# A change to a kernel

A Trainium2 kernel in raw Bass. Each change is traced through the code before it is run; then its result is given, and at the end why.

## The inputs

From the reference program:

~~~python
D_MODEL = 1024
BATCH = 1
SEQ = 512
DEPTH = 2
DEC_BATCH = 8
DEC_SEQ = 8
PAST_LEN = 4096
PAGE_SIZE = 128
EXPAND = 2
D_MIX = EXPAND * D_MODEL
HEAD_DIM = 64
H_A = D_MIX // (2 * HEAD_DIM)
H_B = D_MIX // (2 * HEAD_DIM)
H_KV_B = 2
R_B = H_B // H_KV_B
A_PATTERNS = ((128, 1), (512, 4), (2048, 16))
A_WINDOW = 2048
CMP_BLOCK = 32
CMP_HIDDEN = 128
SLC_BLOCK = 64
SLC_TOPN = 16
SLC_QBLOCK = 64
WIN_B = 512
WIN_QBLOCK = 128
C_DK = 128
C_DV = 128
H_C = D_MIX // C_DK
C_CHUNK = 64
N_EVEN = (DEPTH + 1) // 2
N_ODD = DEPTH // 2
ALPHA = (2 * DEPTH) ** 0.25
BETA = (8 * DEPTH) ** -0.25
SCALE = HEAD_DIM ** -0.5
LN_EPS = 1e-5
RMS_EPS = 1e-6
NEG = -1e30
FORCE = 1e4
AB_SIZES = (H_A * HEAD_DIM,) * 4 + (H_B * HEAD_DIM,) + (H_KV_B * HEAD_DIM,) * 6 + (H_B * HEAD_DIM, 3 * H_B)
AB_COLS = sum(AB_SIZES)
AB_OFFSETS = tuple(int(o) for o in np.cumsum(AB_SIZES)[:-1])
AB_VALUE_SLOTS = (2, 6, 8, 10)
kernel_name = 'hybrid_dilated_nsa_hgrn2_step'
~~~

The reference program's inputs, by name, type and shape:

~~~text
x_prompt: float32 [1, 512, 1024]
x_sample: float32 [8, 8, 1024]
cache_a_k: float32 [1, 8, 2048, 16, 64]
cache_a_v: float32 [1, 8, 2048, 16, 64]
cache_b_cmp_k: float32 [1, 320, 128, 2, 64]
cache_b_cmp_v: float32 [1, 320, 128, 2, 64]
cache_b_slc_k: float32 [1, 320, 128, 2, 64]
cache_b_slc_v: float32 [1, 320, 128, 2, 64]
cache_b_win_k: float32 [1, 8, 512, 2, 64]
cache_b_win_v: float32 [1, 8, 512, 2, 64]
state_c: float32 [1, 8, 16, 128, 128]
page_table: int32 [8, 32]
w_in_ab: float32 [1, 1024, 6960]
w_out_ab: float32 [1, 2048, 1024]
cmp_pe_k: float32 [1, 32, 64]
cmp_w1_k: float32 [1, 2048, 128]
cmp_w2_k: float32 [1, 128, 64]
cmp_pe_v: float32 [1, 32, 64]
cmp_w1_v: float32 [1, 2048, 128]
cmp_w2_v: float32 [1, 128, 64]
w_in_c: float32 [1, 1024, 8192]
c_norm_g: float32 [1, 2048]
w_out_c: float32 [1, 2048, 1024]
lb_param: float32 [2, 2048]
ln_g: float32 [2, 1024]
ln_b: float32 [2, 1024]
~~~

## The kernel

This version passes the check below. Parts that the changes do not touch are left out, as marked.

~~~python
from contextlib import ExitStack
import numpy as np
import concourse.bass as bass
from concourse import mybir
ALU = mybir.AluOpType
ACT = mybir.ActivationFunctionType
AX_X = mybir.AxisListType.X
F32 = mybir.dt.float32
I32 = mybir.dt.int32
U32 = mybir.dt.uint32
P = 128
D_MODEL = 1024
KD = D_MODEL // P
SEQ = 512
NB = 8
NT = 8
TS = NB * NT
TOK = SEQ + TS
TILES = SEQ // P
HD = 64
HA = 16
HB = 16
KVB = 2
RB = HB // KVB
# ... lines 25 to 28 left out
CB = 32
NBLK = PAST // CB
PBLK = SEQ // CB
NSEL = PAST // 64 + 1
CHID = 128
# ... lines 34 to 46 left out
    def __init__(self, eng, sem, start=0):
        self.eng, self.sem, self.start, self.steps = eng, sem, start, 0
# ... lines 49 to 53 left out
    kept, last = None, None
# ... lines 55 to 62 left out
        Space.last = self
        return self.stack.__exit__(*a)
    def clear_last(self, sp):
        for sem in Space.last.sems:
            sp.sem_clear(sem)
    def sb(self, name, shape, dt=F32):
        return self.stack.enter_context(self.nc.sbuf_tensor(f"{self.tag}_{name}", shape, dt))
    def bank(self, name, shape=(P, 512)):
        return self.stack.enter_context(self.nc.psum_tensor(f"{self.tag}_{name}", list(shape), F32))
    def sem(self, name):
        self.sems.append(self.sem_stack.enter_context(self.nc.semaphore(f"{self.tag}_{name}")))
        return self.sems[-1]
    def pool_dma_sem(self, name):
        return Space.kept.enter_context(self.nc.semaphore(f"{self.tag}_{name}"))
def turn_tokens(nc, rows, xT, ident, ident_in, page_loads, page_rows, ahead):
    with Space(nc, "t0") as s:
        x = s.sb("x", [P, TILES + 1, D_MODEL])
        turned = [s.bank(f"turned{b}", (P, 4, P)) for b in range(4)]
        x_ready = [s.sem(f"x_ready{m}") for m in range(TILES + 1)]
        turn_done, copied, ident_ready, pages_ready = (s.sem(n) for n in ("turn_done", "copied", "ident_ready", "pages_ready"))
# ... lines 83 to 120 left out
AB_UNITS = ([("b", KC, 408, 0, 0), ("b", KC + 408, 360, 0, 1)] + [("k", KA + 512 * i, 512, 0, i) for i in range(2)]
# ... lines 122 to 133 left out
def project_ab(nc, xT, main, main_in, w_in, z, qT, gT, kv, kv_b, sgl, cmp_weights, pe_bias, pTc, vd, zs, ident, d, moved):
    NU, HALF = len(AB_UNITS), SEQ // 2
    N_ROWS = sum(u[0] in "bk" for u in AB_UNITS)
# ... lines 137 to 160 left out
    stored = [Space.kept.enter_context(nc.semaphore(f"pab_stored{u}")) for u in range(2)]
# ... lines 162 to 167 left out
    with Space(nc, "pab") as s:
# ... lines 169 to 172 left out
        NCHUNK, HG = CB * HD // P, P // PBLK
        w1 = gT[0][:, 0:4, :].rearrange("p a (b n) -> p (a b) n", n=CHID)
        xc = gT[0][:, 4:8, :].rearrange("p a c -> p (a c)")[:, 0:2 * NCHUNK * (KVB * PBLK + 1)].rearrange("p (u k n) -> p u k n", u=2, k=NCHUNK)
        sc = gT[1][:, 0:2, :].rearrange("p a (b h n) -> p (a b) h n", b=2, h=HB)
        w2 = s.sb("second", [CHID, 3, HD])
# ... lines 178 to 184 left out
        turned, blocks_read, hid_done, h_ready, hid_read, m_done, kc_ready, vc_ready = (
            s.sem(n) for n in ("turned", "blocks_read", "hid_done", "h_ready", "hid_read", "m_done", "kc_ready", "vc_ready"))
# ... lines 187 to 191 left out
        def weights_in(engine, u):
            group = [x for x in range(u + 1) if (x >= N_ROWS) == (u >= N_ROWS) and x % 2 == u % 2]
            sem = slot_in[u % 2] if u >= N_ROWS else (main_in, other_in)[u % 2]
            engine.wait_ge(sem, 16 * sum(len(ab_loads(w_in, AB_UNITS[x], buffer(x)[0])) for x in group))
        with nc.Block() as block:
# ... lines 197 to 213 left out
            def _(pe):
# ... lines 215 to 281 left out
                def rows(u):
# ... lines 283 to 476 left out
            def _(pool):
                def load_first(u):
                    wa = cmp_weights[u][1]
# ... lines 480 to 482 left out
                for u in range(NU):
# ... lines 484 to 495 left out
                    if u == 0:
                        load_first(0)
                        for v, (pe, wa, wb) in enumerate(cmp_weights):
                            pool.dma_start(xc[:, v, :, KVB * PBLK:], pe.rearrange("e (k c) d -> (e c d) k", c=2).unsqueeze(2),
                                           allow_slow_non_contiguous=True).then_inc(cw_in, 16)
                            for side in range(2 - v):
                                pool.dma_start(w2[:, 2 * v + side, :], wb.rearrange("e h d -> (e h) d")).then_inc(cw_in, 16)
# ... lines 503 to 516 left out
        for c, width, sample, rows in samples:
# ... lines 518 to 520 left out
    def all_published(engine):
        engine.wait_ge(published, 16 * n_published)
    def rows_stored(engine):
        for u in (NU - 2, NU - 1):
            engine.wait_ge(stored[u % 2], z_count[u])
    return finish, all_published, rows_stored
class Norm:
# ... lines 528 to 534 left out
        self.bias = s.sb("bias", [P, D_MODEL])
# ... lines 536 to 538 left out
    def load(self, sp):
        sp.dma_start(self.gain[:, :], self.gain_row.broadcast_to([P, D_MODEL])).then_inc(self.gain_ready, 16)
        sp.dma_start(self.bias[:, :], self.bias_row.broadcast_to([P, D_MODEL])).then_inc(self.gain_ready, 16)
# ... lines 542 to 544 left out
        for half in range(2):
# ... lines 546 to 559 left out
def attend_prompt(nc, qT, gT, kv, kv_b, sgl, pTc, vd, ident, bias_p, out, finish, ahead):
    UNITS = [("A", p, p) for p in range(8)] + [(kind, r, 8 + r) for r in range(RB) for kind in "SW"]
    NU, NJ = len(UNITS), TILES * len(UNITS)
# ... lines 563 to 565 left out
    with Space(nc, "ap") as s:
        bias = [s.sb(f"bias{u}", [P, 2, SEQ]) for u in range(2)]
        kT_a = [s.sb(f"kTa{u}", [P, SEQ]) for u in range(2)]
        kT_b = {"S": s.sb("kTs", [P, SEQ]), "W": s.sb("kTw", [P, SEQ])}
# ... lines 570 to 573 left out
        bT = [s.bank(f"bT{h}") for h in range(2)]
# ... lines 575 to 601 left out
        with nc.Block() as block:
            @block.sync
            def _(sp):
# ... lines 605 to 607 left out
                for grp in range(16):
                    if grp >= 2:
                        sp.wait_ge(s_read, 8 * (grp - 1 if grp - 2 < 8 else 8 + 2 * (grp - 9)))
                    sp.dma_start(bias[grp % 2][:, :, :], bias_p[grp]).then_inc(bias_in[grp % 2], 16)
# ... lines 612 to 691 left out
            def _(act):
                for i in STEPS:
                    if 0 <= i - LAG < NJ:
# ... lines 695 to 699 left out
                        nc.scalar.copy(half_of(j, 0), bT[0][:, 0:cols].rearrange("p (b q) -> p b q", q=HD)).then_inc(t_read[0], 1)
# ... lines 701 to 708 left out
                    if ku is not None:
# ... lines 710 to 712 left out
                        nc.scalar.copy(keys_of(ku)[:, :], bT[0][:, :]).then_inc(t_read[0], 1)
# ... lines 714 to 716 left out
            def _(dve):
                for i in STEPS:
# ... lines 719 to 737 left out
                    if 0 <= i - LAG < NJ:
# ... lines 739 to 743 left out
                        nc.vector.tensor_copy(half_of(j, 1), bT[1][:, 0:cols].rearrange("p (b q) -> p b q", q=HD)).then_inc(t_read[1], 1)
# ... lines 745 to 771 left out
def merge(nc, h, z, o_a, o_cmp, o_slc, o_win, x_prompt, x_sample, w_out, ln_g, ln_b, x1, x1T, ident, arena, ahead_in, rows_stored, loads, next_weights, kept_rows, kept_in):
    n, rows = TS, slice(SEQ, TOK)
    with Space(nc, "mab") as s:
# ... lines 775 to 784 left out
        acc_s, turned = s.bank("acc_s"), [s.bank(f"turned{b}", (P, 4, P)) for b in range(3)]
        w_in = [s.sem(f"w_in{k}") for k in range(16)]
# ... lines 787 to 792 left out
        with nc.Block() as block:
            @block.sync
            def _(sp):
                for k in range(16):
                    if MERGE_W <= k < 8:
                        sp.dma_start(w[k], w_rows[k * P:(k + 1) * P, :]).then_inc(w_in[k], 16)
                    if k >= 8:
                        for g in range(KVB):
                            r = 1024 + 512 * g + 64 * (k - 8)
                            sp.dma_start(w[k][64 * g:64 * g + 64, :], w_rows[r:r + 64, :]).then_inc(w_in[k], 16)
                    if k >= MERGE_H:
                        sp.dma_start(hT[k], h[k]).then_inc(w_in[k], 16)
                    if k == 3:
# ... lines 806 to 809 left out
                        sp.dma_start(gl[:, :, :].rearrange("p a b -> p (a b)"), z[rows, GL:GL + 48]).then_inc(in_ready, 16)
# ... lines 811 to 826 left out
            def _(act):
# ... lines 828 to 830 left out
                for b in range(4):
                    act.wait_ge(turn_done, b + 1)
                    nc.scalar.copy(hs[:, 4 * b:4 * b + 4, :], turned[b % 3][:, :, 0:n]).then_inc(turn_copied, 1)
                def turn_in(i):
                    m = ORDER[i]
                    k = P if m < TILES else n
                    for half in range(2):
                        f = 4 + 2 * i + half
                        act.wait_ge(turn_done, f + 1)
                        nc.scalar.copy(x1T[:, 4 * half:4 * half + 4, m * P:m * P + k], turned[f % 3][:, :, 0:k]).then_inc(turn_copied, 1)
# ... lines 841 to 843 left out
                nc.scalar.copy(y2[:, :], acc_s[n:P, :]).then_inc(y2_ready, 1)
# ... lines 845 to 857 left out
            def _(dve):
# ... lines 859 to 871 left out
                for i, m in enumerate(ORDER):
# ... lines 873 to 878 left out
                    nc.vector.tensor_tensor(x1[0:k, m, :], norm.r[0:k, :], norm.bias[0:k, :], ALU.add).then_inc(normed, 1)
                    dve.wait_ge(normed, i + 1)
            @block.tensor
            def _(pe):
# ... lines 883 to 905 left out
                for k in range(16):
                    if k >= MERGE_H:
                        pe.wait_ge(w_in[k], 16 * ((0 if k < MERGE_W else 1 if k < 8 else 2) + 1))
# ... lines 909 to 945 left out
def attend_sample_a(nc, z, cache_k, cache_v, o, on, ident, consts, arena, ring_in, new_in_ring, next_rows, idx, spare_in):
    NP, NF, NK, RING = HA // 2, 5, 10, 13
    KEYS = NK * P + NT
    QUAD = 4 * NT
    (kc, kl), (vc, vl) = cache_parts(cache_k), cache_parts(cache_v)
    with Space(nc, "sa") as s:
# ... lines 952 to 957 left out
        kT_new = s.sb("kT_new", [P, NP, TS])
# ... lines 959 to 961 left out
        bias, own = s.sb("bias", [P, KEYS]), s.sb("own", [P, 4, HD])
        nmax3, nmax, den, rden = s.sb("nmax3", [P, 3]), s.sb("nmax", [P, 1]), s.sb("den", [P, 1]), s.sb("rden", [P, 1])
        wide = s.sb("wide", [P, 4, HD])
        bT = [s.bank(f"bT{w}") for w in range(4)]
# ... lines 966 to 968 left out
        new_in, copied = ([s.sem(f"{n}{u}") for u in range(2)] for n in ("new_in", "copied"))
        stored = [s.pool_dma_sem(f"stored{u}") for u in range(2)]
        bias_ready, zeroed, turned, scored, s_read, max_ready, exp_done = (
            s.sem(n) for n in ("bias_ready", "zeroed", "turned", "scored", "s_read", "max_ready", "exp_done"))
# ... lines 973 to 977 left out
        def freed(engine, at):
            b, n = parts[at]
            if n < NF:
                engine.wait_ge(turned, key_fill(b, n, 3) + 1)
            else:
                engine.wait_ge(weighed, NF * b + n - NF + 1)
# ... lines 984 to 987 left out
        def copies(n, e):
            return (n - e) // 2 + 1
        with nc.Block() as block:
            @block.sync
            def _(sp):
# ... lines 993 to 1007 left out
                sp.dma_start(bias[:, :], consts["bias_a_s"]).then_inc(bias_ready, 16)
# ... lines 1009 to 1024 left out
            def _(pool):
                for u in range(2):
                    for i in (2 + 2 * u, 3 + 2 * u):
                        freed(pool, max(at for at in range(len(parts)) if at % RING == i))
                    pool.indirect_dma_start(spare[u][:, :], None,
                                            next_rows[u].rearrange("e n (s c) g d -> (e n s) (c g d)", c=CB),
                                            bass.IndirectOffsetOnAxis(ap=idx[:, 0:1], axis=0)).then_inc(spare_in[u], 16)
            @block.tensor
            def _(pe):
                def bank_free(n):
                    if n >= 4:
                        pe.wait_ge(copied[n % 2], copies(n - 4, n % 2))
                    return bT[n % 4]
# ... lines 1038 to 1048 left out
                def scores(b, f):
                    for e in range(2):
                        pe.wait_ge(copied[e], copies(key_fill(b, f, 3), e))
                    if b >= 1 and f % 2 == 0:
                        pe.wait_ge(s_read, 3 * (b - 1) + f // 2 + 1)
                    for half in range(2):
                        for c in range(4):
                            j, rows = 2 * c + half, slice(QUAD * c, QUAD * (c + 1))
                            last = nc.tensor.matmul(bS[f // 2][rows, 2 * P * (f % 2):2 * P * (f % 2 + 1)], q_own[:, b, j, :],
                                                    kT[(NF * b + f) % 3][:, j, :], start=(half == 0), stop=(half == 1))
                    if f == NF - 1:
                        for half in range(2):
                            for c in range(4):
                                j, rows = 2 * c + half, slice(QUAD * c, QUAD * (c + 1))
                                last = nc.tensor.matmul(bS[2][rows, 2 * P:2 * P + NT], q_own[:, b, j, :],
                                                        kT_new[:, j, b * NT:(b + 1) * NT], start=(half == 0), stop=(half == 1))
# ... lines 1065 to 1074 left out
                def weigh(b):
                    for e in range(2):
                        pe.wait_ge(copied[e], copies(weight_fill(b, 2), e))
# ... lines 1078 to 1080 left out
                    for c in range(4):
                        rows, cols = slice(QUAD * c, QUAD * (c + 1)), slice(4 * HD * c, 4 * HD * (c + 1))
                        nc.tensor.matmul(bO[rows, 0:4 * HD], pT_new[:, rows], v_new[b % 2][:, cols], start=True, stop=False)
                    for f in range(NF):
                        at = place[b, NF + f]
                        pe.wait_ge(slot_in[at % RING], 16 * (at // RING) + 16)
                        for t in range(2):
                            for c in range(4):
                                rows, cols = slice(QUAD * c, QUAD * (c + 1)), slice(4 * HD * c, 4 * HD * (c + 1))
                                last = nc.tensor.matmul(bO[rows, 0:4 * HD], pT[:, 2 * f + t, rows], ring[at % RING][:, t, cols],
# ... lines 1091 to 1093 left out
                for n, x in enumerate((k_new, q)):
                    for j in range(NP):
                        last = nc.tensor.transpose(bT[n][:, j * TS:(j + 1) * TS], x[:, j * P:(j + 1) * P], ident[0:TS, 0:TS])
# ... lines 1097 to 1109 left out
            def copy_key(eng, copy, e, b, f):
                for i in range(4):
                    n = key_fill(b, f, i)
                    if n % 2 == e:
# ... lines 1114 to 1116 left out
                        copy(kT[(NF * b + f) % 3][:, 2 * i:2 * i + 2, :].rearrange("p j k -> p (j k)"), bT[n % 4][:, :]).then_inc(copied[e], 1)
            def copy_weights(eng, copy, e, b):
                for i in range(3):
                    n = weight_fill(b, i)
                    if n % 2 == e:
# ... lines 1122 to 1124 left out
                        count = min(4, NK - 4 * i)
                        last = copy(pT[:, 4 * i:4 * i + count, :].rearrange("p t c -> p (t c)"), bT[n % 4][:, 0:count * P])
                        if i == 2:
                            last = copy(pT_new[:, :], bT[n % 4][0:NT, 2 * P:3 * P])
                        last.then_inc(copied[e], 1)
            @block.scalar
            def _(act):
                act.wait_ge(turned, 1)
                nc.scalar.copy(kT_new[:, :, :].rearrange("p j t -> p (j t)"), bT[0][:, :]).then_inc(copied[0], 1)
                for b in range(NB + 1):
                    for f in range(NF):
                        if b < NB:
                            copy_key(act, nc.scalar.copy, 0, b, f)
                        if f == 1 and b >= 1:
                            act.wait_ge(max_ready, b)
                            nc.scalar.activation(sc[(b - 1) % 2][:, :], sc[(b - 1) % 2][:, :], ACT.Exp, bias=nmax[:, :], scale=-1.0,
                                                 accum_out=den[:, :]).then_inc(exp_done, 1)
                        if f == 2 and b >= 1:
                            copy_weights(act, nc.scalar.copy, 0, b - 1)
            @block.vector
            def _(dve):
                def add_bias(b, i):
                    c = slice(512 * i, min(512 * i + 512, KEYS))
# ... lines 1148 to 1150 left out
                    nc.vector.tensor_tensor_reduce(out=sc[b % 2][:, c], in0=bS[i][:, 0:c.stop - c.start], in1=bias[:, c], scale=-1.0,
# ... lines 1152 to 1166 left out
                for half in range(2):
                    for hh in range(2):
                        r, at = slice(HD * hh, HD * hh + HD), 2 * NT * half + NT * hh
                        to = q_own[r, :, :, at:at + NT].rearrange("p b (c s) t -> p b c s t", s=2)[:, :, :, half, :]
                        last = nc.vector.tensor_scalar(to, bT[1][r, :].rearrange("p (c s b t) -> p b c s t", s=2, b=NB, t=NT)[:, :, :, half, :],
                                                       SCALE, None, ALU.mult)
                last.then_inc(copied[1], 1)
                dve.wait_ge(bias_ready, 32)
                for b in range(NB + 1):
                    for f in range(NF):
                        if b < NB:
                            copy_key(dve, nc.vector.tensor_copy, 1, b, f)
                        if f == 2 and b < NB:
                            add_bias(b, 0)
                        if f == 4 and b < NB:
                            add_bias(b, 1)
                        if f == 0 and b >= 1:
                            add_bias(b - 1, 2)
                            dve.wait_ge(s_read, 3 * b)
                            if b >= 2:
                                dve.wait_ge(exp_done, b - 1)
                            nc.vector.tensor_reduce(nmax[:, :], nmax3[:, :], AX_X, ALU.min).then_inc(max_ready, 1)
                        if f == 2 and b >= 1:
                            copy_weights(dve, nc.vector.tensor_copy, 1, b - 1)
                        if f == 4 and b >= 1:
                            outputs(b - 1)
    def out_stored(sp):
        for u in range(2):
# ... lines 1195 to 1226 stand in the diff
                        for g in range(KVB):
                            sp.dma_start(q[:, :, g, :], z[SEQ:TOK, QB + g * RB * HD:QB + (g + 1) * RB * HD].rearrange("p (r d) -> p r d", r=RB)).then_inc(setup_in, 16)
                        for j, c in enumerate((KS, KW)):
                            sp.dma_start(k_old[:, j, :], z[SEQ:TOK, c:c + P]).then_inc(setup_in, 16)
                s.clear_last(sp)
                for to, what, sem in loads:
                    sp.dma_start(to, what).then_inc(sem, 16)
            @block.gpsimd
            def _(pool):
                def gather(i):
                    b, u = divmod(i, 2)
# ... lines 1238 to 1252 stand in the diff
                                                next_rows[u].rearrange("e n (s c) g d -> (e n s) (c g d)", c=CB),
                                                bass.IndirectOffsetOnAxis(ap=idx[:, 0:1], axis=0)).then_inc(first_in[u], 16)
            @block.tensor
            def _(pe):
# ... lines 1257 to 1305 stand in the diff
                        hidden(i, f)
# ... lines 1307 to 1330 stand in the diff
                    b, u = divmod(i, 2)
                    dve.wait_ge(m_done, i + 1)
# ... lines 1333 to 1363 stand in the diff
    NOLD = NKT * P
    pool_rows = [p.rearrange("e n (s c) g d -> (e n s) (c g d)", c=CB) for p in pools]
    wk, wv = (c.rearrange("e b (p c) g d -> (e b) p c (g d)", c=4) for c in (win_k, win_v))
    with Space(nc, "sb") as s:
        xk, xv = ([x, y] for x, y in zip(first, second))
        xwk, xwv = ([s.sb(f"{n}{u}", [P, 4, P]) for u in range(2)] for n in ("xwk", "xwv"))
        v_new = [s.sb(f"v_new{u}", [NT, 2, P]) for u in range(2)]
        kT, kT_w = s.sb("kT", [P, NOLD]), s.sb("kT_w", [P, 4 * P])
        sc, sc_w, pc = s.sb("sc", [P, NOLD + NT]), s.sb("sc_w", [P, 4 * P + NT]), s.sb("pc", [P, P])
        pT = [s.sb(f"pT{u}", [P, 4, P]) for u in range(4)]
        pT_w, pT_n = s.sb("pT_w", [P, 4, P]), s.sb("pT_n", [NT, 2, P])
        pT_c = [s.sb(f"pT_c{u}", [P, P]) for u in range(3)]
        bd = [s.sb(f"bd{u}", [P, NKT, P]) for u in range(2)]
        base, slope_c, bias_new, bias_w, group = consts
        score, score2, top, carrier = s.sb("score", [P, NSEL]), s.sb("score2", [P, NSEL]), s.sb("top", [P, 8]), s.sb("carrier", [1, 4])
        drop = s.sb("drop", [P, NSEL - 1, 2])
        ad = s.sb("ad", [P, P])
        low, low_w, nmax, cmax = s.sb("low", [P, 9]), s.sb("low_w", [P, 2]), s.sb("nmax", [P, 2]), s.sb("cmax", [P, 1])
        den4, den, rden, cden = s.sb("den4", [P, 2, 4]), s.sb("den", [P, 2, 3]), s.sb("rden", [P, 3]), s.sb("cden", [P, 2])
        ob = [s.sb(f"ob{u}", [P, 3, HD]) for u in range(2)]
        bT, bS = [s.bank(f"bT{u}") for u in range(3)], [s.bank(f"bS{u}") for u in range(3)]
        bM, bO = s.bank("bM"), s.bank("bO")
        w_in, copied = ([s.sem(f"{n}{u}") for u in range(2)] for n in ("w_in", "copied"))
        stored = [s.pool_dma_sem(f"stored{u}") for u in range(2)]
        xk_in, xv_in = ([sem, s.pool_dma_sem(n)] for sem, n in zip(first_in, ("xk1_in", "xv1_in")))
        turned, scored, s_read, weighed, o_done, o_read = (
            s.sem(n) for n in ("turned", "scored", "s_read", "weighed", "o_done", "o_read"))
# ... lines 1391 to 1394 left out
        for b in range(-1, NB + 1):
            mine, before, after = 0 <= b < NB, b >= 1, b + 1 < NB
            for kind, j in (("K", 0), ("K", 1), ("K", 2), ("P", 0), ("K", 3), ("P", 1), ("K", 4), ("P", 2), ("K", 5), ("Pc", 0),
                            ("P", 3), ("K", 6), ("P", 4), ("K", 7), ("P", 5), ("W", 0), ("P", 6), ("P", 7), ("Pw", 0), ("Pn", 0)):
                if kind in "KW" and mine:
# ... lines 1400 to 1405 left out
        engine = [f[3] for f in fills]
        SCORES = (0, 1, 2, 3, 4, 5, 6, 7, "w", "n")
        def copies(n):
            return engine[n], sum(e == engine[n] for e in engine[:n + 1])
        def score_no(b, j):
            return len(SCORES) * b + SCORES.index(j)
        with nc.Block() as block:
            @block.sync
            def _(sp):
                def load(b):
# ... lines 1416 to 1418 left out
                    sp.dma_start(xwk[u][:, :, :], wk[b]).then_inc(w_in[u], 16)
                    sp.dma_start(xwv[u][:, :, :], wv[b]).then_inc(w_in[u], 16)
                    for j, c in enumerate((VS, VW)):
                        sp.dma_start(v_new[u][:, j, :], z[SEQ + b * NT:SEQ + (b + 1) * NT, c:c + P]).then_inc(w_in[u], 16)
# ... lines 1423 to 1437 left out
            def _(pool):
                def gather(b, x, rows, ready):
                    pool.indirect_dma_start(x[b % 2][:, :, :].rearrange("p c k -> p (c k)"), None, rows,
                                            bass.IndirectOffsetOnAxis(ap=idx[:, b:b + 1], axis=0)).then_inc(ready[b % 2], 16)
                pool.wait_ge(w_in[0], 64)
                for x, rows, ready in ((xk, pool_rows[0], xk_in), (xv, pool_rows[1], xv_in)):
                    gather(1, x, rows, ready)
# ... lines 1445 to 1457 left out
            def _(pe):
                def begin(n):
                    if n >= 3:
                        e, count = copies(n - 3)
                        pe.wait_ge(copied[e], count)
                    return bT[n % 3]
                def wait_copy(*fill):
                    e, count = copies(number[fill])
                    pe.wait_ge(copied[e], count)
                def own(b):
                    return qd[:, b, :, :, :].rearrange("p g r t -> p (g r t)")
                def blocks(b):
                    if b >= 1:
                        pe.wait_ge(sel_read, b)
                    nc.tensor.matmul(bM[:, 0:P], own(b), kc[:, b, :], start=True, stop=True).then_inc(c_done, 1)
                def groups(b):
                    pe.wait_ge(pc_ready, b + 1)
                    nc.tensor.matmul(bM[:, P:2 * P], group[:, :], pc[:, :], start=True, stop=True).then_inc(g_done, 1)
# ... lines 1476 to 1484 left out
                def window_keys(b):
                    pe.wait_ge(w_in[b % 2], 64 * (b // 2) + 64)
# ... lines 1487 to 1490 left out
                def scores(b, j):
# ... lines 1492 to 1495 left out
                    if j == "n":
                        for i in range(2):
                            last = nc.tensor.matmul(bank[:, i * NT:(i + 1) * NT], own(b), kT_new[:, i, b * NT:(b + 1) * NT], start=True, stop=True)
# ... lines 1499 to 1552 left out
                for b in range(-1, NB + 1):
                    mine, before, after = 0 <= b < NB, b >= 1, b + 1 < NB
# ... lines 1555 to 1582 left out
            def _(act):
                def copy(dst, *fill, rows=P, cols=4 * P):
                    n = number[fill]
                    act.wait_ge(turned, n + 1)
                    nc.scalar.copy(dst, bT[n % 3][0:rows, 0:cols]).then_inc(copied[0], 1)
# ... lines 1588 to 1595 left out
                def exp(b, i):
                    c = slice(1024 * i, 1024 * i + 1024 + (NT if i == 3 else 0))
                    nc.scalar.activation(sc[:, c], sc[:, c], ACT.Exp, bias=nmax[:, 0:1], scale=-1.0, accum_out=den4[:, b % 2, i:i + 1]).then_inc(exp_done, 1)
                for b in range(-1, NB + 1):
                    mine, before, after = 0 <= b < NB, b >= 1, b + 1 < NB
                    if after:
                        act.wait_ge(cmax_ready, b + 2)
                        nc.scalar.activation(pc[:, :], bM[:, 0:P], ACT.Exp, bias=cmax[:, :], accum_out=cden[:, 0:1]).then_inc(c_exp, 1)
# ... lines 1604 to 1623 left out
                    if before:
                        nc.scalar.activation(sc_w[:, :], sc_w[:, :], ACT.Exp, bias=nmax[:, 1:2], scale=-1.0, accum_out=den[:, (b - 1) % 2, 2:3]).then_inc(exp_done, 1)
# ... lines 1626 to 1639 left out
            def _(dve):
# ... lines 1641 to 1647 left out
                def copy_keys(b, j):
# ... lines 1649 to 1652 left out
                    nc.vector.tensor_copy(kT[:, 512 * j:512 * (j + 1)], bT[n % 3][:, :]).then_inc(copied[1], 1)
                def block_max(b):
                    dve.wait_ge(c_done, b + 1)
                    nc.vector.tensor_reduce(cmax[:, :], bM[:, 0:P], AX_X, ALU.max, negate=True).then_inc(cmax_ready, 1)
# ... lines 1657 to 1703 left out
                for b in range(-1, NB + 1):
                    mine, before, after = 0 <= b < NB, b >= 1, b + 1 < NB
# ... lines 1706 to 1737 left out
def recurrence(nc, xT, w_in, consts, const_ready, state0, state_p, state_s, oT, ident, moves, arena, ahead_in, next_weights, next_rows, next_in, bR, spare, spare_free):
# ... lines 1739 to 1742 left out
    with Space(nc, "rec") as s:
# ... lines 1744 to 1773 left out
        rows = [s.sb(f"rows{u}", [P, 2 * P]) for u in range(2)]
# ... lines 1775 to 1783 left out
        product_done, copied, added, summed, tokens = (s.sem(n) for n in ("product_done", "copied", "added", "summed", "tokens"))
# ... lines 1785 to 1791 left out
        turned, own_turned, pairs_done = (s.sem(n) for n in ("turned", "own_turned", "pairs_done"))
# ... lines 1793 to 1801 left out
        with nc.Block() as block:
# ... lines 1803 to 1837 left out
            def _(pe):
# ... lines 1839 to 1860 left out
                def forget_and_queries(h, side, pairs_before, updates_before):
# ... lines 1862 to 1872 left out
                    pe.wait_ge(copied, COPIES * h + 1)
# ... lines 1874 to 1881 left out
                    pe.wait_ge(copied, COPIES * h + 2)
# ... lines 1883 to 1886 left out
                def values_and_gates(h, outputs_before):
# ... lines 1888 to 1900 left out
                    pe.wait_ge(copied, COPIES * h + 3)
# ... lines 1902 to 1906 left out
                    pe.wait_ge(copied, COPIES * h + 4)
# ... lines 1908 to 1922 left out
                def pairs(h):
# ... lines 1924 to 1933 left out
                    nc.tensor.matmul(bX[0:TS, P:P + TS], k_near[:, SEQ:TOK], q_near[:, SEQ:TOK], start=True, stop=True).then_inc(own_turned, 1)
# ... lines 1935 to 1990 left out
                def squares(h):
# ... lines 1992 to 1994 left out
                    nc.tensor.matmul(bX[:, TS:2 * TS], ones[:, :], sq[:, SEQ:TOK], start=True, stop=True).then_inc(ms_done, 1)
# ... lines 1996 to 2031 left out
            def _(act):
# ... lines 2033 to 2036 left out
                def gates(h):
                    act.wait_ge(added, ADDS * (h + 1))
                    nc.scalar.activation(gg[h % 2][:, 0:SEQ], gg[h % 2][:, 0:SEQ], ACT.Silu)
                    nc.scalar.activation(gg[h % 2][:, SEQ:TOK], side[h % 2][:, 2 * TS:3 * TS], ACT.Silu).then_inc(g_ready, 1)
                def copy(h, n, to):
                    act.wait_ge(product_done, PRODUCTS * h + (1, 3, 9, 11)[n])
                    nc.scalar.copy(to, bR[0][:, 0:SEQ // 2]).then_inc(copied, 1)
                for h in range(HC + 1):
# ... lines 2045 to 2047 left out
                    if before:
# ... lines 2049 to 2051 left out
                        nc.scalar.copy(rows[h % 2][:, :], bS[:, 0:2 * P]).then_inc(rows_ready, 1)
                    if behind:
# ... lines 2054 to 2056 left out
                        nc.scalar.copy(v[:, :, :].rearrange("p m v -> p (m v)"), bO[:, :]).then_inc(v_read, 1)
                    if before:
# ... lines 2059 to 2062 left out
                        nc.scalar.copy(side[h % 2][:, :], bS[:, TS:4 * TS]).then_inc(side_read, 1)
                        act.wait_ge(side_read, h + 1)
                        nc.scalar.activation(sf[:, SEQ:TOK], side[h % 2][:, 0:TS], ACT.Exp, scale=-1.0).then_inc(sf_ready, 1)
# ... lines 2066 to 2068 left out
                    if behind:
                        act.wait_ge(turned, h)
                        nc.scalar.copy(kT[:, :, :].rearrange("p m k -> p (m k)"), bU[:, :]).then_inc(kT_ready, 1)
# ... lines 2072 to 2327 left out
def project_out(nc, oT, w_out, x1, kept_rows, ln_g, ln_b, y_rows, ahead, begun, all_stored):
    AHEAD = len(ahead)
    n = TS
    with Space(nc, "out") as s:
# ... lines 2332 to 2336 left out
        w_in = [s.sem(f"w_in{k}") for k in range(16)]
        y_done, ys_done, y2_ready, normed, stored, dve_line, x_in = (
# ... lines 2339 to 2415 left out
    for src, dst, rows in ((d["cache_a_k"], d["out4"], WIN_A), (d["cache_a_v"], d["out5"], WIN_A),
                           (d["cache_b_win_k"], d["out16"], WIN_B), (d["cache_b_win_v"], d["out17"], WIN_B)):
# ... lines 2418 to 2420 left out
def build(nc, d):
    with ExitStack() as top:
        Space.kept, Space.last = top, None
        def keep(stack, name, shape, dt=F32):
            return stack.enter_context(nc.sbuf_tensor(name, shape, dt))
        def sem(name):
            return top.enter_context(nc.semaphore(name))
        arena = [keep(top, f"arena{i}", [P, 4 * D_MODEL]) for i in range(3)]
        ahead = arena[0]
        ident = keep(top, "ident", [P, P])
        pe_bias = [keep(top, f"pe_bias{u}", [P, 1]) for u in range(2)]
# ... lines 2432 to 2440 left out
        with ExitStack() as s:
# ... lines 2442 to 2449 left out
            with ExitStack() as s2:
                xT, main = keep(s2, "xT", [P, KD, TOK]), keep(s2, "pab_w", [P, 7 * D_MODEL])
# ... lines 2452 to 2457 left out
            def load_keys(sp):
                all_published(sp)
                z_stored(sp)
                kc, kl = cache_parts(d["cache_a_k"])
# ... lines 2462 to 2471 left out
        with ExitStack() as s:
# ... lines 2473 to 2477 left out
            kc, vc = (keep(s, n, [P, NB, P]) for n in ("kc", "vc"))
            first = [keep(s, f"first_{n}", [P, CB, P]) for n in "kv"]
            first_in, sb_const_ready = [sem(f"first_{n}_in") for n in "kv"], sem("sb_const_ready")
            qd, kT_new = keep(s, "qd", [P, NB, KVB, RB, NT]), keep(s, "kT_new", [P, 2, TS])
# ... lines 2482 to 2581 left out
~~~

## The check

Each version is built for the chip and then run in the instruction-level simulator with its race detector on. The run must end, and the outputs must be finite and agree with the reference within bounds. A version can fail by a data race, a semaphore race, a deadlock, NaN or inf, wrong values, a read of memory that it has not written, or a refusal by the build. The simulator fills memory that was never written with NaN and refuses most reads of bytes that still belong to an earlier tile.

## Change 1, to the kernel above

~~~diff
--- before.py
+++ after.py
@@ -1195,32 +1195,26 @@
             sp.wait_ge(stored[u], 16 * (NB // 2))
     return out_stored
 def compress_sample(nc, z, pools, idx, weights, pe_bias, x, x_in, kc, vc, next_rows, first, first_in, qd, kT_new, loads, ident):
-    NCHUNK, NU, FILLS = CB * HD // P, 2 * NB, 8
-    ON_ACT = (2, 4, 6)
+    NU, FILLS, EACH = 2 * NB, 4, 8
     pool_rows = [p.rearrange("e n (s c) g d -> (e n s) (c g d)", c=CB) for p in pools]
     with Space(nc, "cmp") as s:
         q = s.sb("q", [TS, RB, KVB, HD])
         k_old = s.sb("k_old", [TS, 2, P])
-        xg = [s.sb(f"xg{u}", [P, KVB, CB * HD]) for u in range(2)]
-        xT = [s.sb(f"xT{u}", [P, NCHUNK, KVB, P]) for u in range(2)]
-        w1 = [s.sb(f"w1{u}", [P, NCHUNK, CHID]) for u in range(2)]
+        xT = [s.sb(f"xT{u}", [P, CB, P]) for u in range(2)]
+        w1 = [s.sb(f"w1{u}", [P, CB, CHID]) for u in range(2)]
         w2 = [s.sb(f"w2{u}", [CHID, 2, HD]) for u in range(2)]
         h = [s.sb(f"h{u}", [CHID, KVB, P]) for u in range(2)]
-        bT, bH, bM = [s.bank(f"bT{u}") for u in range(4)], [s.bank(f"bH{u}") for u in range(2)], [s.bank(f"bM{u}") for u in range(2)]
-        w_in, grouped, copied = ([s.sem(f"{n}{u}") for u in range(2)] for n in ("w_in", "grouped", "copied"))
-        turned, h_done, h_ready, m_done, m_read = (s.sem(n) for n in ("turned", "h_done", "h_ready", "m_done", "m_read"))
+        bT = [[s.bank(f"bT{u}{half}") for half in range(2)] for u in range(2)]
+        bH = [[s.bank(f"bH{u}{g}") for g in range(KVB)] for u in range(2)]
+        w_in, turned, copied = ([s.sem(f"{n}{u}") for u in range(2)] for n in ("w_in", "turned", "copied"))
+        h_done, h_ready, m_done, m_read = (s.sem(n) for n in ("h_done", "h_ready", "m_done", "m_read"))
         setup_in, setup, zeroed = (s.sem(n) for n in ("setup_in", "setup", "zeroed"))
-        def copies(i, f):
-            mine = [e for e in range(FILLS) if (e in ON_ACT) == (f in ON_ACT)]
-            return int(f not in ON_ACT), len(mine) * i + mine.index(f) + 1
-        def group(engine, i, g):
-            b, u = divmod(i, 2)
-            return engine.tensor_copy(xg[u][:, g, :].rearrange("p (c d) -> p c d", c=CB), x[u][:, :, g * HD:(g + 1) * HD]).then_inc(grouped[u], 1)
         with nc.Block() as block:
             @block.sync
             def _(sp):
                 for u, (_, wa, wb) in enumerate(weights):
-                    sp.dma_start(w1[u][:, :, :], wa.rearrange("e (k p) n -> p (e k) n", p=P)).then_inc(w_in[u], 16)
+                    for g in range(KVB):
+                        sp.dma_start(w1[u][g * HD:(g + 1) * HD, :, :], wa.rearrange("e (c d) n -> d (e c) n", d=HD)).then_inc(w_in[u], 16)
                     for side in range(2):
                         sp.dma_start(w2[u][:, side, :], wb.rearrange("e h d -> (e h) d")).then_inc(w_in[u], 16)
                     if u == 0:
@@ -1238,15 +1232,10 @@
                     pool.indirect_dma_start(x[u][:, :, :].rearrange("p c k -> p (c k)"), None, pool_rows[u],
                                             bass.IndirectOffsetOnAxis(ap=idx[:, b:b + 1], axis=0)).then_inc(x_in[u], 16)
                 for i in range(NU):
-                    b, u = divmod(i, 2)
-                    pool.wait_ge(x_in[u], 16 * b + 16)
-                    if i >= 2:
-                        pool.wait_ge(turned, FILLS * (i - 1))
-                    group(nc.gpsimd, i, 0)
-                    if i >= 2:
-                        group(nc.gpsimd, i, 1)
+                    u = i % 2
+                    for half in range(2):
+                        pool.wait_ge(turned[half], FILLS * (i + 1))
                     if i + 2 < NU:
-                        pool.wait_ge(grouped[u], 2 * b + 2)
                         gather(i + 2)
                     else:
                         pool.indirect_dma_start(first[u][:, :, :].rearrange("p c k -> p (c k)"), None,
@@ -1257,49 +1246,51 @@
                 def fill(i, f):
                     b, u = divmod(i, 2)
                     if f == 0:
-                        pe.wait_ge(grouped[u], 2 * b + 2)
+                        pe.wait_ge(x_in[u], 16 * b + 16)
                     n = FILLS * i + f
-                    if n >= 4:
-                        e, count = copies(*divmod(n - 4, FILLS))
-                        pe.wait_ge(copied[e], count)
-                    for j in range(4):
-                        k, g = 2 * f + j // 2, j % 2
-                        last = nc.tensor.transpose(bT[f % 4][:, j * P:(j + 1) * P], xg[u][:, g, k * P:(k + 1) * P], ident[:, :])
-                    last.then_inc(turned, 1)
+                    for half in range(2):
+                        if n >= 2:
+                            pe.wait_ge(copied[half], n - 1)
+                    for j in range(EACH):
+                        for half in range(2):
+                            r = slice(HD * half, HD * half + HD)
+                            last = nc.tensor.transpose(bT[f % 2][half][:, j * HD:(j + 1) * HD], x[u][r, EACH * f + j, :], ident[r, r])
+                            if j == EACH - 1:
+                                last.then_inc(turned[half], 1)
                 def hidden(i, f):
-                    e, count = copies(i, f)
-                    pe.wait_ge(copied[e], count)
+                    for half in range(2):
+                        pe.wait_ge(copied[half], FILLS * i + f + 1)
                     if f == 0 and i >= 2:
-                        pe.wait_ge(h_ready, i - 1)
-                    if f == 0 and i < 2:
-                        pe.wait_ge(setup, 2 + i)
-                    for k in (2 * f, 2 * f + 1):
-                        last = nc.tensor.matmul(bH[i % 2][:, 0:KVB * P], w1[i % 2][:, k, :], xT[i % 2][:, k, :, :].rearrange("p g n -> p (g n)"),
-                                                start=(k == 0), stop=(k == NCHUNK - 1))
+                        pe.wait_ge(m_read, i - 1)
+                    if f == 0 and i == 0:
+                        pe.wait_ge(setup, 3)
+                    for c in range(EACH * f, EACH * f + EACH):
+                        for g in range(KVB):
+                            r = slice(HD * g, HD * g + HD)
+                            last = nc.tensor.matmul(bH[i % 2][g][:, 0:P], w1[i % 2][r, c, :], xT[i % 2][r, c, :],
+                                                    start=(c == 0), stop=(c == CB - 1))
                     if f == FILLS - 1:
                         last.then_inc(h_done, 1)
                 def out(i):
                     pe.wait_ge(h_ready, i + 1)
-                    if i >= 2:
-                        pe.wait_ge(m_read, i - 1)
                     if i % 2 == 0:
-                        last = nc.tensor.matmul(bM[0][:, 0:KVB * P], w2[0][:, :, :].rearrange("p a d -> p (a d)"),
+                        last = nc.tensor.matmul(bH[0][0][:, 0:KVB * P], w2[0][:, :, :].rearrange("p a d -> p (a d)"),
                                                 h[0][:, :, :].rearrange("p g n -> p (g n)"), start=True, stop=True)
                     else:
                         for g in range(KVB):
-                            last = nc.tensor.matmul(bM[1][:, g * HD:(g + 1) * HD], h[1][:, g, :], w2[1][:, 0, :], start=True, stop=True)
+                            last = nc.tensor.matmul(bH[1][0][:, g * HD:(g + 1) * HD], h[1][:, g, :], w2[1][:, 0, :], start=True, stop=True)
                     last.then_inc(m_done, 1)
                 for f in range(FILLS):
                     fill(0, f)
                 pe.wait_ge(setup_in, 16 * 4)
                 for r in range(RB):
-                    nc.tensor.transpose(bH[0][:, r * TS:(r + 1) * TS], q[:, r, :, :].rearrange("p g d -> p (g d)"), ident[0:TS, 0:TS])
+                    nc.tensor.transpose(bH[0][0][:, r * TS:(r + 1) * TS], q[:, r, :, :].rearrange("p g d -> p (g d)"), ident[0:TS, 0:TS])
                 for j in range(2):
-                    last = nc.tensor.transpose(bH[1][:, j * TS:(j + 1) * TS], k_old[:, j, :], ident[0:TS, 0:TS])
+                    last = nc.tensor.transpose(bH[0][1][:, j * TS:(j + 1) * TS], k_old[:, j, :], ident[0:TS, 0:TS])
                 last.then_inc(setup, 1)
                 for i in range(NU):
                     if i < 2:
-                        pe.wait_ge(w_in[i], 48)
+                        pe.wait_ge(w_in[i], 64)
                     for f in range(FILLS):
                         if i + 1 < NU:
                             fill(i + 1, f)
@@ -1307,24 +1298,26 @@
                         if f == 1 and i >= 1:
                             out(i - 1)
                 out(NU - 1)
-            def turn_in(engine, copy, i, f):
-                e, count = copies(i, f)
-                engine.wait_ge(turned, FILLS * i + f + 1)
+            def turn_in(engine, copy, i, f, half):
+                engine.wait_ge(turned[half], FILLS * i + f + 1)
                 if i >= 2:
                     engine.wait_ge(h_done, i - 1)
-                copy(xT[i % 2][:, 2 * f:2 * f + 2, :, :].rearrange("p k g n -> p (k g n)"), bT[f % 4][:, :]).then_inc(copied[e], 1)
+                copy(xT[i % 2][:, EACH * f:EACH * f + EACH, HD * half:HD * half + HD],
+                     bT[f % 2][half][:, :].rearrange("p (c n) -> p c n", n=HD)).then_inc(copied[half], 1)
             @block.scalar
             def _(act):
                 for i in range(NU + 1):
                     if i < NU:
-                        for f in ON_ACT:
-                            turn_in(act, nc.scalar.copy, i, f)
+                        for f in range(FILLS):
+                            turn_in(act, nc.scalar.copy, i, f, 0)
                     if i >= 1:
                         act.wait_ge(h_done, i)
                         if i >= 3:
                             act.wait_ge(m_done, i - 2)
-                        nc.scalar.activation(h[(i - 1) % 2][:, :, :].rearrange("p g n -> p (g n)"), bH[(i - 1) % 2][:, 0:KVB * P], ACT.Silu,
-                                             bias=pe_bias[(i - 1) % 2][:, :]).then_inc(h_ready, 1)
+                        for g in range(KVB):
+                            last = nc.scalar.activation(h[(i - 1) % 2][:, g, :], bH[(i - 1) % 2][g][:, 0:P], ACT.Silu,
+                                                        bias=pe_bias[(i - 1) % 2][:, :])
+                        last.then_inc(h_ready, 1)
             @block.vector
             def _(dve):
                 def result(i):
@@ -1333,31 +1326,28 @@
                     if u == 0:
                         for g in range(KVB):
                             r = slice(g * HD, (g + 1) * HD)
-                            last = nc.vector.tensor_copy(kc[r, b, :], bM[0][r, g * P:(g + 1) * P])
+                            last = nc.vector.tensor_copy(kc[r, b, :], bH[0][0][r, g * P:(g + 1) * P])
                     else:
-                        last = nc.vector.tensor_copy(vc[:, b, :], bM[1][:, 0:P])
+                        last = nc.vector.tensor_copy(vc[:, b, :], bH[1][0][:, 0:P])
                     last.then_inc(m_read, 1)
                 def queries():
                     dve.wait_ge(setup, 1)
                     dve.wait_ge(zeroed, 1)
                     for g in range(KVB):
                         rows = slice(g * HD, (g + 1) * HD)
-                        last = nc.vector.tensor_scalar(qd[rows, :, g, :, :], bH[0][rows, :].rearrange("p (r b t) -> p b r t", r=RB, b=NB),
+                        last = nc.vector.tensor_scalar(qd[rows, :, g, :, :], bH[0][0][rows, :].rearrange("p (r b t) -> p b r t", r=RB, b=NB),
                                                        SCALE, None, ALU.mult)
                     last.then_inc(setup, 1)
-                    nc.vector.tensor_copy(kT_new[:, :, :].rearrange("p j t -> p (j t)"), bH[1][:, 0:2 * TS]).then_inc(setup, 1)
+                    nc.vector.tensor_copy(kT_new[:, :, :].rearrange("p j t -> p (j t)"), bH[0][1][:, 0:2 * TS]).then_inc(setup, 1)
                 for i in range(NU + 2):
-                    if i < 2:
-                        dve.wait_ge(x_in[i], 16)
-                        group(nc.vector, i, 1)
                     if i == 0:
                         nc.vector.memset(qd[:, :, :, :, :], 0.0).then_inc(zeroed, 1)
                     if i == 1:
                         queries()
                     for f in range(FILLS):
-                        if i < NU and f not in ON_ACT:
-                            turn_in(dve, nc.vector.tensor_copy, i, f)
-                        if f == 3 and i >= 2:
+                        if i < NU:
+                            turn_in(dve, nc.vector.tensor_copy, i, f, 1)
+                        if f == 1 and i >= 2:
                             result(i - 2)
 def attend_sample_b(nc, z, pools, idx, win_k, win_v, first, first_in, second, kc, vc, qd, kT_new, consts, const_ready, o_cmp, o_slc, o_win, ident, ahead):
     NKT, TC, GONE = CB, 8, -2e4
~~~

### Trace

1. The hunks in order.
   - Constants: FILLS goes 8 to 4, EACH = 8. `xg`, `grouped`, `copies`, `group`, `ON_ACT` and `bM` go. `xT` becomes [P, 32, P], `w1` [P, 32, CHID]. PSUM is `bT[2][2]` and `bH[2][2]`. `turned` and `copied` become one per half.
   - Sync: two `w1` loads per u.
   - Pool: only the wait on `turned` and the gathers remain.
   - PE: `fill` transposes 64-row halves of `x`. `hidden` contracts 64 rows per g. `out` and the set-up reuse `bH`. `w_in` threshold is 64.
   - ACT: half 0 copies, two Silu per unit. DVE: half 1 copies, `result` at f == 1, sources renamed.

2. Space. `xg` released 2 x 16,384 B per partition. `xT` stays 2 x 16,384. `w1` grows from 2 x 8,192 to 2 x 16,384. The net is 16 KiB less. PSUM: 4 `bT` + 4 `bH` = 8 banks, against 4 + 2 + 2 before. Semaphores: 6 + 4 + 3 = 13, against 14; all pass through `s.sem`, so `clear_last` still sees them.

3. Moved addresses. With `xg` gone, `w1` sits lower and is written at block start. Could that overwrite something the previous Space still stores? After `q` (4 KiB) and `k_old` (1 KiB) the old code wrote about 80 KiB of `xg`, `xT` and `w1`, also with no wait on `stored`. The new code writes about 64 KiB there, so the new range lies inside the old one. The writers differ, though, and attend_sample_a's store lines and `Space.__exit__` are left out. No printed line shows an overlap; a small doubt remains.

4. Weight layout. Old `w1` had row p of chunk k, index 128k + p = 64c + d. New: `"e (c d) n -> d (e c) n"` into partitions 64g..64g+63, so `w1[64g+d, c, :]` is weight row 64c + d. The source has 64 x 32 x 128 elements with 512 B contiguous runs, and the destination [64, 32, 128] matches. Each u raises `w_in[u]` by 2 x 16 + 2 x 16 = 64, and `pe.wait_ge(w_in[i], 64)` is the full count. The Trainium skill's DMA page says only the full count means landed, which holds here.

5. Transposes. `x[u][r, 8f+j, :]` is [64, 128] with partitions n and columns (g d). Identity `ident[r, r]` is [64, 64] at the same start partition, 0 or 64. Output is [128, 64] in columns 64j, and 8 x 64 = 512 columns fill one bank. The copy views the bank as (c n) and writes `xT[:, 8f:8f+8, 64half:64half+64]`, shape [128, 8, 64] on both sides. Thus `xT[64g+d, c, n] = x[n, c, 64g+d]`. f = 0..3 covers c = 0..31 and both halves cover n = 0..127, so every element read by `hidden` has been written.

6. Row tiles and banks. Partitions 0-63 and 64-127 are different row tiles, which the PSUM page of the Trainium skill forbids from writing one bank at once. Half 0 writes `bT[.][0]`, half 1 `bT[.][1]`; g 0 writes `bH[.][0]`, g 1 `bH[.][1]`. The question is the set-up: both groups use partitions 0-63, yet the second goes to `bH[0][1]`, later written by row tile 1. `hidden(0, 0)` waits for setup 3, one from PE and two from DVE after its reads. That separates them.

7. Hidden sum. For each g the loop runs c = 0..31, start at c 0, stop at 31, over 64 d rows: 2,048 terms as before. Two groups are open together, but in different banks, so neither start clears the other's bits. Transposes between them touch only `bT`, and `out(i-1)` touches `bH[(i-1)%2][0]`, never the open pair.

8. One increment for two groups. `last.then_inc(h_done, 1)` is on g = 1, c = 31. Could g = 0 still be in flight in its own row tile? The Trainium skill's TensorE page says matmuls complete in program order, concurrent tiles included, and calls a single increment on the last tile sound. It covers `bH[.][0]`, and the reads of `xT`.

9. `bT` reuse. For n = 4i + f the bank pair is f % 2 = n % 2. The wait is `copied[half] >= n - 1`, i.e. copies 0..n-2 complete. n = 2 needs 1; n = 5 needs 4; n = 63 needs 62. Each `copied` has one incrementing engine. The copy of fill n waits `turned[half] >= n + 1`, raised on j = 7 of that half. Exact.

10. `x` reuse. Pool for i = 0 waits both `turned` at 4, then gathers unit 2; i = 13 waits 56 and gathers 15; i = 14, 15 gather into `first`. `fill(2, 0)` waits `x_in[0] >= 32`. Is the removed `x_in` wait on Pool missed? `turned` at 4 follows PE's `x_in[0] >= 16`, so one gather per slot is in flight. The first read of either slot waits 16, which earlier code supplies through `spare_in`. DVE no longer reads `x`, so its removed wait protects nothing.

11. `xT` and `h` reuse. `turn_in(i)` waits `h_done >= i - 1`, i.e. hidden(i-2) done. Silu for unit i-1 waits `m_done >= i - 2`, i.e. out(i-3) done. `h_ready` is on the second Silu; the PSUM page says ScalarE's queue is strict FIFO, and the TensorE page says the same of ACT. `out` reads both g after it.

12. `bH` reuse is the riskiest. `out(i)` overwrites `bH[i%2][0]` after `h_ready >= i + 1`, when both Silu reads have ended. DVE reads it after `m_done >= i + 1`. `hidden(i, 0)` waits `m_read >= i - 1`, the count of result(i-2): i = 2 needs 1, i = 15 needs 14. For `bH[i%2][1]`, `out(i-2)` on the same PE queue had already waited `h_ready >= i - 1`. Unit 1 has fresh banks and needs no wait. In `out` for odd i, the second start clears only bits and columns differ, so g 0's data stays. Even i: rows 64g, columns 128g are copied to `kc`, as before.

13. Deadlock at the start. PE fills 0..3; ACT and DVE copy them. Set-up goes out, setup = 1. `fill(1, 0)` (n = 4) needs 3. `hidden(0, 0)` needs setup 3: DVE finishes unit 0's copies, then `queries()` at i = 1. `fill(1, 2)` needs 5: ACT is already in i = 1 and copies before waiting for `h_done`. All `fill(1, f)` precede `hidden(0, 3)`. This moves.

14. Middle, PE i = 1: `fill(2, 1)` needs 8, done. `out(0)` needs `h_ready` 1, given by ACT at its i = 1 after `h_done` 1. DVE at i = 2 copies f = 0, 1, then `result(0)` waits `m_done` 1. `fill(2, 2)` needs `copied[1]` 9, the copy before that result. Then `hidden(2, 0)` needs `m_read` 1, already given. With `result` left at f == 3 it would also have followed, so f == 1 is only sooner.

15. Last: PE i = 15 has no fills. `hidden(15, 0)` needs `m_read` 14 from DVE i = 15, f = 1, whose `m_done` 14 came from out(13) at PE i = 14. `out(14)` needs `h_ready` 15, given at ACT i = 15. ACT i = 16 waits `h_done` 16 and `m_done` 14; `out(15)` follows. DVE i = 16 and 17 finish results 14 and 15. No cycle.

16. Weighing. Layout, counts and bank ownership agree. The riskiest new access is `out` and `hidden` sharing `bH[.][0]`, closed by `pe.wait_ge(m_read, i - 1)`. What remains is the address shift of step 3 and how the simulator treats concurrent row tiles with one increment. The forecast is that it passes.

Verdict before the run: it passes the check (chance of passing: 86 in 100).

### Result

The version passed the check.

## Why change 1 passed

A near version failed with a data race:

~~~text
PsumBankConflict: PSUM bank conflict (core 0): Activation READ(cmp_bH0) and the earlier PE WRITE(cmp_bH0) both use PSUM bank 4, partitions 0-31, and nothing orders them: the earlier instruction is PE instruction #4651 and engine Activation is only synchronized with PE instructions through #4630.
Prior Instruction I-10620 :  PE Matmult out=[dt.float32@cmp_bH0_set+128:[[512, 128], [1, 128]]] in=[dt.float32@cmp_xT1_set+256:[[4096, 64], [1, 128]], dt.float32@cmp_w11_set+256:[[4096, 64], [1, 128]]] start_tensor_calc=False stop_tensor_calc=False tile_size=(64, 128) tile_position=(0, 0) 
[cut]
~~~

From that version to this one (the hunks that bear on the fault; 3 others are left out):

~~~diff
--- before.py
+++ after.py
@@ -1206,5 +1206,5 @@
         h = [s.sb(f"h{u}", [CHID, KVB, P]) for u in range(2)]
         bT = [[s.bank(f"bT{u}{half}") for half in range(2)] for u in range(2)]
-        bH, bM = [s.bank(f"bH{g}") for g in range(KVB)], [s.bank(f"bM{u}") for u in range(2)]
+        bH = [[s.bank(f"bH{u}{g}") for g in range(KVB)] for u in range(2)]
         w_in, turned, copied = ([s.sem(f"{n}{u}") for u in range(2)] for n in ("w_in", "turned", "copied"))
         h_done, h_ready, m_done, m_read = (s.sem(n) for n in ("h_done", "h_ready", "m_done", "m_read"))
@@ -1262,5 +1262,5 @@
                         pe.wait_ge(copied[half], FILLS * i + f + 1)
                     if f == 0 and i >= 2:
-                        pe.wait_ge(h_ready, i - 1)
+                        pe.wait_ge(m_read, i - 1)
                     if f == 0 and i == 0:
                         pe.wait_ge(setup, 3)
@@ -1268,5 +1268,5 @@
                         for g in range(KVB):
                             r = slice(HD * g, HD * g + HD)
-                            last = nc.tensor.matmul(bH[g][:, P * (i % 2):P * (i % 2) + P], w1[i % 2][r, c, :], xT[i % 2][r, c, :],
+                            last = nc.tensor.matmul(bH[i % 2][g][:, 0:P], w1[i % 2][r, c, :], xT[i % 2][r, c, :],
                                                     start=(c == 0), stop=(c == CB - 1))
                     if f == FILLS - 1:
@@ -1274,12 +1274,10 @@
                 def out(i):
                     pe.wait_ge(h_ready, i + 1)
-                    if i >= 2:
-                        pe.wait_ge(m_read, i - 1)
                     if i % 2 == 0:
-                        last = nc.tensor.matmul(bM[0][:, 0:KVB * P], w2[0][:, :, :].rearrange("p a d -> p (a d)"),
+                        last = nc.tensor.matmul(bH[0][0][:, 0:KVB * P], w2[0][:, :, :].rearrange("p a d -> p (a d)"),
                                                 h[0][:, :, :].rearrange("p g n -> p (g n)"), start=True, stop=True)
                     else:
                         for g in range(KVB):
-                            last = nc.tensor.matmul(bM[1][:, g * HD:(g + 1) * HD], h[1][:, g, :], w2[1][:, 0, :], start=True, stop=True)
+                            last = nc.tensor.matmul(bH[1][0][:, g * HD:(g + 1) * HD], h[1][:, g, :], w2[1][:, 0, :], start=True, stop=True)
                     last.then_inc(m_done, 1)
                 for f in range(FILLS):
@@ -1318,5 +1316,5 @@
                             act.wait_ge(m_done, i - 2)
                         for g in range(KVB):
-                            last = nc.scalar.activation(h[(i - 1) % 2][:, g, :], bH[g][:, P * ((i - 1) % 2):P * ((i - 1) % 2) + P], ACT.Silu,
+                            last = nc.scalar.activation(h[(i - 1) % 2][:, g, :], bH[(i - 1) % 2][g][:, 0:P], ACT.Silu,
                                                         bias=pe_bias[(i - 1) % 2][:, :])
                         last.then_inc(h_ready, 1)
~~~

The place most easily broken is the Silu read of unit i-1 while PE accumulates unit i. On PE, `hidden(i, 0)` starts right after `hidden(i-1, 3)` and one `fill`, and nothing makes it wait for that Silu. Ordering is therefore not what protects the pair; the bank is. The passing version writes `bH[i % 2][g][:, 0:P]` and reads `bH[(i - 1) % 2][g][:, 0:P]`, which are always different banks.

The near version had one `bH[g]` for both parities and split it only by columns, `P * (i % 2)`. Its wait `pe.wait_ge(h_ready, i - 1)` covers unit i-2 only. The message fits: the PE write is at `cmp_bH0_set+128` with `cmp_xT1_set` and `cmp_w11_set`, an odd unit's middle matmul. The Activation read of `cmp_bH0` is the Silu of the even unit before it: ACT reads `bH` only in the Silu, and the odd unit's own Silu waits on `h_done` for this write. Disjoint columns do not help: the message names bank 4, partitions 0-31, and the PSUM page of the Trainium skill likewise puts the rule at bank and quadrant.

The two added banks come from dropping `bM`, so `out` lands in `bH[.][0]`. There `h_ready >= i + 1` holds it behind the Silu, and `pe.wait_ge(m_read, i - 1)` holds the next `hidden` of that parity behind DVE's read.

The trace in hindsight. The forecast was right. Step 12 decided it, tracing each owner of a `bH` bank in turn: Silu, `out`, DVE and the next `hidden` of the same parity. Step 7 supports it by keeping `out(i-1)` off the open pair. Neither step says outright that the Silu of unit i-1 overlaps `hidden(i)` with no wait between them; the parity index they use settles it.

Step 3 rested on left-out store lines, and step 10 took the first `x_in` increments to be those on `spare_in`, which the two share only through calls that are left out. The pass settles both doubts for the simulator, together with step 16's question about row tiles under one increment. On a chip all three are not run.

To carry over. When PSUM buffers are merged or re-split in a software-pipelined loop, check that the bank one engine reads for the previous unit differs from the bank PE writes for the current one, or that a wait orders them; separate columns of one bank in the same quadrant are not enough.
